# A change to a kernel

A Trainium2 kernel in raw Bass. Each change is traced through the code before it is run; then its result is given, and at the end why.

## The inputs

From the reference program:

~~~python
D_MODEL = 1024
BATCH = 1
SEQ = 512
DEPTH = 2
GRID_W = 64
CTX_LEN = 256
D_MIX = D_MODEL
GROUP_W = D_MIX // 4
HEAD_DIM = 64
NA_HEADS = GROUP_W // HEAD_DIM
NA_WIN_ROWS = 8
NA_WIN_COLS = 16
CONV_CH = GROUP_W
CONV_K = 31
GQA_Q_HEADS = GROUP_W // HEAD_DIM
GQA_KV_HEADS = GQA_Q_HEADS // 2
DIFF_HEADS = 4
DIFF_QK_DIM = GROUP_W // (2 * DIFF_HEADS)
DIFF_V_DIM = 2 * DIFF_QK_DIM
N_EXPERTS = 16
D_EXPERT = D_MODEL
EC_CAPACITY_FACTOR = 2
Q_BLOCK = 128
ROPE_BASE = 10000.0
EPS = 1e-6
IN_SPLITS = (
    NA_HEADS * HEAD_DIM, NA_HEADS * HEAD_DIM, NA_HEADS * HEAD_DIM,
    2 * CONV_CH,
    GQA_Q_HEADS * HEAD_DIM, GQA_KV_HEADS * HEAD_DIM, GQA_KV_HEADS * HEAD_DIM,
    2 * DIFF_HEADS * DIFF_QK_DIM, 2 * DIFF_HEADS * DIFF_QK_DIM, DIFF_HEADS * DIFF_V_DIM,
)
D_IN = sum(IN_SPLITS)
IN_OFFSETS = tuple(int(v) for v in np.cumsum(IN_SPLITS)[:-1])
kernel_name = "hybrid_parallel_group_diffusion_block"
~~~

The reference program's inputs, by name, type and shape:

~~~text
x: float32 [1, 512, 1024]
c: float32 [1, 1024]
ctx: float32 [1, 256, 1024]
c_ctx: float32 [1024]
norm1_g: float32 [2, 1024]
w_mod: float32 [2, 1024, 6144]
b_mod: float32 [2, 6144]
w_in: float32 [2, 1024, 2560]
na_rpb: float32 [2, 4, 15, 31]
conv_dw_w: float32 [2, 31, 256]
conv_dw_b: float32 [2, 256]
conv_ln_g: float32 [2, 256]
conv_ln_b: float32 [2, 256]
conv_pw_w: float32 [2, 256, 256]
conv_pw_b: float32 [2, 256]
gqa_qn_g: float32 [2, 64]
gqa_kn_g: float32 [2, 64]
diff_lq1: float32 [2, 32]
diff_lk1: float32 [2, 32]
diff_lq2: float32 [2, 32]
diff_lk2: float32 [2, 32]
diff_norm_g: float32 [2, 64]
w_out: float32 [2, 1024, 1024]
norm2_g: float32 [2, 1024]
w_router: float32 [2, 1024, 16]
w_gate: float32 [2, 16, 1024, 1024]
w_up: float32 [2, 16, 1024, 1024]
w_down: float32 [2, 16, 1024, 1024]
final_g: float32 [1024]
~~~

## The kernel

This version passes the check below. Parts that the changes do not touch are left out, as marked.

~~~python
from contextlib import ExitStack
import math
import numpy as np
import concourse.bass as bass
from concourse import mybir
F32 = mybir.dt.float32
I32 = mybir.dt.int32
U32 = mybir.dt.uint32
ALU = mybir.AluOpType
ACT = mybir.ActivationFunctionType
AX = mybir.AxisListType
P = 128
D = 1024
KD = D // P
LAT, CTX = 512, 256
TOK = LAT + CTX
TL, TC = LAT // P, CTX // P
LAYERS = 2
# ... lines 19 to 24 left out
E = 16
# ... lines 26 to 28 left out
BLK = 512
MOD_BLOCKS = 6 * D // BLK
IN_BLOCKS = 5
OUT_BLOCKS = D // BLK
PAIRS = E // 2
# ... lines 34 to 67 left out
N_EX, N_PT = 8, 2
PT_AT = WORK_AT
EX_AT = PT_AT + N_PT * 2 * TOK
# ... lines 71 to 73 left out
XT_AT = 4 * D
# ... lines 75 to 92 left out
def program(nc, a, out):
    ctx = ExitStack()
    with ctx:
        def sb(name, shape):
            return ctx.enter_context(nc.sbuf_tensor(name, shape, F32))
# ... lines 98 to 106 left out
        mod = sb("mod", [P, LAYERS, 48, 2])
# ... lines 108 to 113 left out
        rows_l = ctx.enter_context(nc.sbuf_tensor("rows_l", [P, PAIRS], I32))
        rows_c = ctx.enter_context(nc.sbuf_tensor("rows_c", [64, PAIRS], I32))
        add_l = ctx.enter_context(nc.sbuf_tensor("add_l", [64, E], I32))
# ... lines 117 to 122 stand in the diff
        def view(at, *shape, parts=P):
            n = int(np.prod(shape))
            v = arena[0:parts, at:at + n]
            if len(shape) == 2:
                v = v.rearrange("p (a b) -> p a b", b=shape[1])
            if len(shape) == 3:
                v = v.rearrange("p (a b c) -> p a b c", b=shape[1], c=shape[2])
            return v
        def sm(l, name):
            lo, hi = SMALL[name]
            return small[:, l, lo:hi]
        def cst(name, parts=P):
# ... lines 135 to 140 stand in the diff
        val = view(V_AT, 6, 640)
        acc, th, z = view(ACC_AT, 2, ACCW), view(TH_AT, 2, TOK), view(Z_AT, 2, ZW)
        a_raw = arena[:, ACC_AT:ACC_AT + 2 * TOK].rearrange("p (a b) -> p a b", b=TOK)
        tab = view(TAB_AT, 4, LAT)
        tmp = [view(TA_AT, TOK), view(TB_AT, TOK), view(TH_AT, TOK)]
        conv_y = view(Z_AT, 2, TOK)
        hn_tmp = [tmp[0], tmp[1], view(ACC_AT, TOK)]
        rope_tmp = [view(ACC_AT + TOK + i * LAT, LAT) for i in range(2)]
        ex = view(EX_AT, N_EX, TOK)
# ... lines 150 to 158 left out
        slot_l, gate_l, gate_c = view(SLOT_AT, PAIRS), view(SLOT_AT + 8, E), view(SLOT_AT + 24, PAIRS)
        slot_c = view(SLOT_AT + 32, PAIRS)
        iota_of = (view(XT_AT, LAT), iota)
        s_of = (view(XT_AT + LAT, LAT), s_lat)
        s_ctx, yc = view(XC_AT, CTX), view(EX_AT + 3 * TOK, D)
        y_two = u[:, :, :].rearrange("p k t -> p (k t)")[:, 4 * D:6 * D].rearrange("p (e d) -> p e d", d=D)
# ... lines 165 to 170 stand in the diff
        lg = view(LG_AT, 6, E)
        rank_t = view(SLOT_AT + 64, 64, parts=E).bitcast(U32)
        HE_L = (HE_AT, NINTH_AT + KD * BLK)
        he_of = [[view(HE_L[l] + i * KD * 64, KD, 64) for i in range(3 - l)] for l in range(LAYERS)]
        h_tok_of = [[view(at_ + i * 512, 512) for i in range(3 - l)] for l, at_ in enumerate((HTOK_AT, YL_AT))]
        xe_of = [[view(XE_AT + i * KD * 192, KD, 192) for i in range(2)], [view(HE_L[1] + 2 * KD * 64, KD, P)] * 2]
        assert HE_L[1] + 2 * KD * 64 + KD * P <= YL_AT
# ... lines 178 to 189 stand in the diff
                SINCE[n] = n_
                sig[n, 0] = sig[n, 1] = ctx.enter_context(nc.semaphore(n))
        def since(n, l):
            return l * SINCE[n]
        per_layer = "tap e_clear u_st e_s e_g e_xmm e_xev e_gu e_tanh e_h e_dn e_y e_sc e_acc self".split()
# ... lines 195 to 201 left out
        def parts_of(l, second=False):
            both = [(0, LAT, 0), (LAT, CTX, 1)]
            return both[:1] if (l and second) else both
        IN_ORDER = (1, 2, 0, 3, 4)
        MOD_C = MOD_BLOCKS
        STREAM = [("mod", m) for m in range(4)] + [("in", 0, 0)] + [("mod", m) for m in (4, 5)]
        STREAM += [("in", 0, 1)] + [("mod", m) for m in (6, 7)] + [("in", 0, b) for b in (2, 3, 4)]
# ... lines 209 to 215 stand in the diff
            for key in STREAMS[l]:
                at[key] = n_at
                n_at += 1
            at["exp", l] = n_at
            n_at += 12 * PAIRS
        LAST_7 = at["exp", 0] + max(j for j, s in enumerate(EXP_SLOTS[0]) if s == 7)
# ... lines 222 to 247 left out
        P_STEPS = [("blk", 0), v[0], v[1], ("mod", 4), v[2], ("pick", 4), v[3], ("mod", 5), v[4], ("pick", 5), v[5],
# ... lines 249 to 291 left out
        for l in range(LAYERS):
            at_l = Attention()
            at_l.base = dict(totals)
            tiles = [("lat", t) for t in range(TL)] + [("ctx", t) for t in range(TC if l == 0 else 0)]
# ... lines 296 to 327 left out
        def bias_table(l):
            return slots[slot_of[at["bias", l]]].rearrange("p k n -> p (k n)")[:, 0:4 * BIAS_DR * GRID_W]
# ... lines 330 to 332 left out
            q, j, _ = f
            return pair_at(q) + 4.0 / 9.0 * j
# ... lines 335 to 340 stand in the diff
            sp.dma_start(cond[:], a["cond"]).then_inc(sig["loaded"], 16)
            sp.dma_start(const[:], a["const"]).then_inc(sig["loaded"], 16)
# ... lines 343 to 356 left out
            for l in range(LAYERS):
# ... lines 358 to 368 left out
                for j in range(12 * PAIRS):
# ... lines 370 to 376 left out
                    elif j < 10 and s == 6:
                        sp.wait_ge(sig["u_st", l], 16 * (TL + (TC if l == 0 else 0)))
                    elif j < 10 and s in (7, 9):
                        sp.wait_ge(sig["ut_ev", l], since("ut_ev", l) + 2 * (TL + (TC if l == 0 else 0)))
                    fill(at["exp", l] + j, a["w_exp"][l, j // 12, j % 12])
            for k in range(KD):
                sp.wait_ge(sig["fin_out"], k + 1)
# ... lines 384 to 386 left out
        def _(pe):
# ... lines 388 to 396 left out
            def pay():
                while owed:
# ... lines 399 to 405 stand in the diff
                elif m >= 4:
                    pe.wait_ge(sig["mod_ev"], m - 1)
                for k in range(KD):
                    for c in range(2):
                        g = 2 * c + k % 2
                        mm = pe.matmul(ps[32 * g:32 * g + 32, bank, 0:256], cond_w[:, k, :],
                                       w[:, k, 256 * c:256 * c + 256], start=k < 2, stop=k >= KD - 2,
                                       tile_position=(0, 32 * g))
                mm.then_inc(sig["mod_mm"], 1)
                pay()
                owed.append((at["mod", m], sig["mod_mm"], m + 1))
            def mod_pick(m, bank, tok, c0=256):
                pe.wait_ge(sig["mod_cp"], m + 1)
                for x in range(2):
                    mm = pe.matmul(ps[:, bank, c0 + 4 * x:c0 + 4 + 4 * x], tok[:, P * x:P * x + P], cst("pick"),
                                   start=True, stop=True)
                mm.then_inc(sig["mod_pk"], 1)
            def modulation(ms):
                for m in ms:
                    mod_products(m, mod_bank(m))
                    if m > ms[0]:
# ... lines 427 to 451 stand in the diff
                for step in P_STEPS:
                    what = step[0]
                    if what == "blk":
# ... lines 455 to 458 left out
                        if blk == 0:
                            pe.wait_ge(sig["n1_root", l], since("n1_root", l) + 1)
                    elif what == "t":
                        kind, _, ct, _ = T_TILES[step[1]]
                        if nt >= 2:
                            pe.wait_ge(sig["t_ev", l], since("t_ev", l) + nt - 1)
# ... lines 465 to 555 left out
                if l == 0:
                    pe.wait_ge(sig["mod_ev"], MOD_LATE[0])
                at_l, s, s0 = A[l], at_sem, A[l].base
                steps = [(p - 0.57, "scores", p) for p in range(len(at_l.pairs))]
# ... lines 560 to 566 stand in the diff
                        qt, kt, rows, _ = sources(kind, g)
                        if i:
                            pe.wait_ge(s["s_max"], s0["units"] + 2 * i)
# ... lines 570 to 586 left out
                    elif what == "turn":
                        q, j, _ = at_l.fills[i]
                        h0, (where, _), _ = at_l.quads[q]
                        if i >= 4:
# ... lines 591 to 596 stand in the diff
                        for x, y in enumerate(blocks_):
                            p, e = at_l.heads[h0 + y // n]
                            mm = pe.transpose(ps[:, 3 + i % 4, P * x:P * x + P],
                                              ex[:, (2 * p + e) % N_EX, P * (y % n):P * (y % n) + P], cst("ident"))
                        mm.then_inc(s["t_mm"], 1)
                    elif what == "values":
# ... lines 603 to 609 left out
                        for x, kt in enumerate(ktiles):
                            for e in range(2):
                                p, y = at_l.heads[h0 + e]
                                v0 = sources(*at_l.pairs[p][:2])[3][y]
                                c0 = P * (len(ktiles) * e + x)
                                mm = pe.matmul(ps[64 * e:64 * e + 64, 7, 0:P], val[:, kt, v0:v0 + HD], pt[:, i % N_PT, c0:c0 + P],
# ... lines 616 to 624 stand in the diff
                if l == 0:
                    pe.wait_ge(sig["mod_ev"], MOD_N[0])
                for i in range(2):
                    pe.wait_ge(sig["dn_sq", l], since("dn_sq", l) + i + 1)
                    for t0, n, c in wp:
                        mm = pe.matmul(ps[:, 2 * i + c, 0:n], cst("ones_h"), ex[:, i, t0:t0 + n], start=True, stop=True)
# ... lines 631 to 638 left out
                for i in range(KD):
# ... lines 640 to 650 left out
                    pay()
                    if ct == 3:
# ... lines 653 to 665 stand in the diff
                        mod_products(m, 4 + m % 2)
                    pay()
                    for m in MOD_N:
                        mod_pick(m, 4 + m % 2, MOD_TOK["out"][m % 2])
                nt = TL + (TC if l == 0 else 0)
# ... lines 671 to 683 left out
                mm.then_inc(sig["r_mm", l], 1)
                pe.wait_ge(sig["o_ev", l], since("o_ev", l) + 8)
                if l == 0:
                    pe.wait_ge(sig["mod_ev"], MOD_R[0])
                for x in range(2 * nt):
                    if x == UT_FIRST:
                        pe.wait_ge(sig["r_aff", l], since("r_aff", l) + 1)
                        for t in range(nt):
                            mm = pe.transpose(ps[0:E, t // 4, P * (t % 4):P * (t % 4) + P], lg[:, t, :], cst("ident"))
                        mm.then_inc(sig["r_tr", l], 1)
# ... lines 694 to 771 left out
                pe.wait_ge(sig["mod_ev"], 2 * MOD_BLOCKS)
                for pp in range(PAIRS // 2):
                    for half_p in range(2):
                        buf, pair = half_p, 2 * pp + half_p
                        pe.wait_ge(sig["e_xev", l], pp * 8 + (half_p + 1) * 4)
# ... lines 777 to 784 left out
                        def transpose_h(i):
                            pe.wait_ge(sig["e_h", l], pp * (2 * NI) + NI * half_p + i + 1)
# ... lines 787 to 789 left out
                        def scatter(part):
                            if part == 0:
                                pe.wait_ge(sig["e_s", l], pp * 2 + half_p + 1)
                                pe.wait_ge(sig["e_xev", l], min(pair + 2, PAIRS) * 4)
                            pe.wait_ge(sig["e_y", l], DN * pair + DN // 2 * (part + 1))
                            for dt in range(4 * part, 4 * part + 4):
# ... lines 796 to 804 stand in the diff
                            for e in range(2):
                                n = n0 + 2 * x + e
                                w.append(ready(n))
                                if both and x == 0:
                                    pe.wait_ge(sig["e_y", l], pp * (2 * DN) + (DN * half_p + 4 + e))
# ... lines 810 to 815 left out
                            if both:
                                if x == 0:
                                    pe.wait_ge(sig["e_y", l], pp * (2 * DN) + (DN * half_p + 6))
# ... lines 819 to 822 left out
                        for dh in range(2):
                            w = []
                            for i in range(NI):
# ... lines 826 to 839 left out
                                if dn == 1:
                                    for ii in range(1, NI):
                                        transpose_h(ii)
                                    if not both:
                                        pe.wait_ge(sig["e_acc", l], (pp * 2 + half_p) * 8)
# ... lines 845 to 858 left out
                if both:
                    pe.wait_ge(sig["e_s", l], 1)
                    pe.wait_ge(sig["e_y", l], DN * PAIRS + DN // 2)
                    for dt in range(KD):
                        if dt == KD // 2:
                            pe.wait_ge(sig["e_y", l], DN * (PAIRS + 1))
                        pe.wait_ge(sig["e_acc", l], FILLS - 1 + dt)
# ... lines 866 to 875 stand in the diff
            act.activation(cond_t[:], cond[:], ACT.Tanh, scale=0.5).then_inc(sig["cond_tanh"], 1)
            def mod_copy(m, bank, tok):
                act.wait_ge(sig["mod_mm"], m + 1)
# ... lines 879 to 884 stand in the diff
                        if k >= 3:
                            act.wait_ge(sig["n2_add", l], since("n2_add", l) + k - 2)
                        act.activation(ex[:, k % 2 if k else 3, 0:t1], h[:, k, 0:t1], ACT.Square).then_inc(sig["n2_sq", l], 1)
                        continue
                    if k >= 2:
                        act.wait_ge(sig["n1_mm", l], since("n1_mm", l) + k - 1)
                    if l:
                        act.wait_ge(sig["e_acc", l - 1], FILLS + k + 1)
                    act.activation(ex[:, k % 2, 0:t1], h[:, k, 0:t1], ACT.Square).then_inc(sig["n1_sq", l], 1)
                if which == "n2":
# ... lines 895 to 901 stand in the diff
                if which == "n2" and l == 0:
                    for m in MOD_N:
                        mod_copy(m, 4 + m % 2, MOD_TOK["out"][m % 2])
                sh = 0 if which == "n1" else 24
                for t0, n, c in parts:
                    for k in range(KD):
# ... lines 908 to 913 stand in the diff
                    act.wait_ge(sig["lam_dot"], 2 * LAYERS)
                    act.activation(lam[:, 0:4], lam[:, 0:4], ACT.Exp).then_inc(sig["lam_exp"], 1)
                norm("n1", l, parts_of(l))
                act.wait_ge(sig["n1_u", l], since("n1_u", l) + 2 * KD)
                nt = nv = 0
                pc = parts_of(0)[:2 - l]
                wc = pc[-1][0] + pc[-1][1]
                for step in P_STEPS:
                    what = step[0]
                    if what == "t":
# ... lines 924 to 926 left out
                        act.wait_ge(sig["t_mm", l], since("t_mm", l) + nt + 1)
# ... lines 928 to 949 left out
                    elif what == "c_var":
                        act.wait_ge(sig["c_var", l], since("c_var", l) + 1)
                        act.activation(tmp[2][:, 0:wc], bank2(6, wc), ACT.Sqrt,
                                       bias=cst("eps")).then_inc(sig["c_root", l], 1)
# ... lines 954 to 960 left out
                    elif what == "c_pw":
                        co = step[1]
                        act.wait_ge(sig["c_pw", l], since("c_pw", l) + co + 1)
                        act.activation(conv_y[:, co, 0:wc], bank2(6, wc), ACT.Identity, scale=0.5,
                                       bias=sm(l, "pw_b")[:, co:co + 1]).then_inc(sig["c_out", l], 1)
                    elif what == "hn_sq":
                        i = step[1]
                        wd = t_width(l, HN[i][1])
                        act.activation(hn_tmp[i][:, 0:wd], qk[:, HN[i][0], 0:wd], ACT.Square).then_inc(sig["hn_sq", l], 1)
                    elif what == "hn":
# ... lines 971 to 973 left out
                        act.activation(hn_tmp[i][:, 0:wd], bank2(HN_BANK[i], wd), ACT.Sqrt,
                                       bias=cst("eps")).then_inc(sig["hn_root", l], 1)
# ... lines 976 to 980 left out
                last.then_inc(sig["c_y", l], 1)
                at_l, s, s0 = A[l], at_sem, A[l].base
# ... lines 983 to 990 stand in the diff
                                       bias=negmax[:, i % 16:i % 16 + 1],
                                       accum_out=sums[:, i % 16:i % 16 + 1]).then_inc(s["s_exp"], 1)
                    elif what == "turned":
# ... lines 994 to 1007 left out
                for i in range(2):
                    act.activation(ex[:, i, 0:wc], u[:, 6 + i, 0:wc], ACT.Square).then_inc(sig["dn_sq", l], 1)
                for i in range(2):
                    act.wait_ge(sig["dn_mm", l], since("dn_mm", l) + i + 1)
                    act.activation(ex[:, i, 0:wc], bank2(2 * i, wc), ACT.Sqrt, bias=cst("eps")).then_inc(sig["dn_root", l], 1)
                act.wait_ge(sig["dn_done", l], since("dn_done", l) + 2)
                norm("n2", l, parts_of(l, True))
                nt = TL + (TC if l == 0 else 0)
                act.wait_ge(sig["r_cp", l], since("r_cp", l) + 1)
                act.activation(lg[:, 0:nt, :], lg[:, 0:nt, :], ACT.Exp).then_inc(sig["r_exp", l], 1)
                for x in range(2 * nt):
                    if x == UT_FIRST:
                        act.wait_ge(sig["r_tr", l], since("r_tr", l) + 1)
# ... lines 1021 to 1050 left out
                for pp in range(PAIRS // 2):
                    for half_p in range(2):
# ... lines 1053 to 1065 left out
                        def take_y(dh, i):
                            act.wait_ge(sig["e_dn", l], pp * (2 * DN) + DN * half_p + (DN // 2) * dh + i + 1)
                            final = both and 2 * pp + half_p + 1 == PAIRS
# ... lines 1069 to 1104 left out
                        more = 2 * pp + half_p + 1 < PAIRS
                        if more:
                            take_gather(1 - half_p, pp * 2 + half_p + 1, range(2))
                        for i in range(1, NI):
                            take_y(0, i)
                        if more:
# ... lines 1111 to 1123 stand in the diff
            def link(ins, key):
                selfs[key] = selfs.get(key, 0) + 1
                ins.then_inc(sig[key], 1)
                dve.wait_ge(sig[key], selfs[key])
            dve.wait_ge(sig["loaded"], 48)
            for l in range(LAYERS):
                lv = sm(l, "lam").rearrange("p (a b) -> p a b", b=DQ)
                for i in range(2):
                    dve.tensor_tensor_reduce(ex[:, i, 0:DQ], lv[:, 2 * i, :], lv[:, 2 * i + 1, :], 1.0, 0.0, ALU.mult,
                                             ALU.add, lam[:, 2 * l + i:2 * l + i + 1]).then_inc(sig["lam_dot"], 1)
# ... lines 1134 to 1137 left out
            dve.tensor_copy(cond_w[:, :, :].rearrange("p k (r c) -> p k r c", c=2),
                            cond[:].unsqueeze(2).to_broadcast([P, KD, 16, 2])).then_inc(sig["cond_done"], 1)
# ... lines 1140 to 1145 left out
            def mod_copy(m, bank, tok):
                dve.wait_ge(sig["mod_mm"], m + 1)
                dve.tensor_copy(tok, ps[:, bank, 0:256]).then_inc(sig["mod_cp"], 1)
            def mod_add(m, bank, l, j, c0=256):
                dve.wait_ge(sig["mod_pk"], m + 1)
                dve.tensor_tensor(mod[:, l, bass.ds(j * 4, 4), :].rearrange("p (c x) d -> p x c d", x=2),
                                  ps[:, bank, c0:c0 + 8].rearrange("p (x c d) -> p x c d", x=2, c=2),
                                  bm[:, l, bass.ds(j * 4, 4), :].rearrange("p (c x) d -> p x c d", x=2),
                                  ALU.add).then_inc(sig["mod_ev"], 1)
# ... lines 1155 to 1159 left out
            def make_gain(l, i):
                g = sm(l, ("norm1", "norm2")[i]).rearrange("p (k c) -> p k c", c=2)
                dve.scalar_tensor_tensor(gain[:, i, :, :], mod[:, l, 24 * i + 8:24 * i + 16, :], 1.0, g, ALU.add,
                                         ALU.mult).then_inc(sig["gain_done"], 1)
                dve.wait_ge(sig["gain_done"], 2 * l + i + 1)
            def invert(l, part):
                t0, n, c = part
# ... lines 1167 to 1179 stand in the diff
                    dve.wait_ge(sig["n1_root", 0], 1)
                    for part in parts_of(0):
                        invert(0, part)
                    modulation(range(4))
                    dve.wait_ge(sig["mod_ev"], 4)
# ... lines 1185 to 1190 left out
                if l == 0:
                    steps = [x for x in P_STEPS if x[0] in ("mod", "pick")]
# ... lines 1193 to 1198 left out
                dve.wait_ge(sig["z_zero", l], since("z_zero", l) + 1)
                if l == 0:
                    dve.wait_ge(sig["y_zero"], 16)
# ... lines 1202 to 1246 left out
                def head_norm(i):
# ... lines 1248 to 1252 left out
                    dve.scalar_tensor_tensor(qk[:, tile, 0:wd], qk[:, tile, 0:wd], gcol, hn_tmp[i][:, 0:wd], ALU.mult,
                                             ALU.mult).then_inc(sig["hn_done", l], 1)
                def rotate(i):
# ... lines 1256 to 1258 left out
                    dve.tensor_tensor(t, ps[:, 2 * (i % 2), :], tab[:, tb + 1, :], ALU.mult).then_inc(sig["rp_done", l], 1)
                    link(dve.tensor_tensor(qk[:, tile, 0:LAT], qk[:, tile, 0:LAT], tab[:, tb, :], ALU.mult), me)
                    dve.wait_ge(sig["rp_done", l], since("rp_done", l) + i + 1)
                    dve.tensor_tensor(qk[:, tile, 0:LAT], qk[:, tile, 0:LAT], t, ALU.add).then_inc(sig["rp_add", l], 1)
# ... lines 1263 to 1281 left out
                steps = [(u // 2 + 1.05 + 0.01 * (u % 2), "top", u) for u in range(2 * len(at_l.pairs))]
                for p, (kind, _, _, _) in enumerate(at_l.pairs):
# ... lines 1284 to 1290 stand in the diff
                        kind, g, where, t = at_l.pairs[p]
                        dst, low = ex[:, i % N_EX, :], negmax[:, i % 16:i % 16 + 1]
# ... lines 1293 to 1301 left out
                        if kind == "N" and where == "lat":
                            if p < 8:
                                dve.wait_ge(sig["bias_done", l], since("bias_done", l) + 1)
# ... lines 1305 to 1307 left out
                            dve.tensor_tensor_reduce(dst[:, 0:kn], src, bt[:, 2 * g + x, off:off + kn], -1.0, low,
                                                     ALU.add, ALU.min, low).then_inc(s["s_max"], 1)
# ... lines 1310 to 1313 left out
                        if i == 2 * last_biased + 1:
                            dve.wait_ge(s["s_max"], s0["units"] + i + 1)
                            dve.sem_inc(used[slot_of[at["bias", l]]], 1)
                    elif what == "inverse":
                        p, x = i
                        kind = at_l.pairs[p][0]
                        if kind == "D":
# ... lines 1321 to 1327 left out
                            dve.scalar_tensor_tensor(e0, e1, rsum[:, c + 1:c + 2], e0, ALU.mult, ALU.add).then_inc(s["s_rec"], 1)
                        else:
                            c = (2 * p + x) % 16
                            dve.wait_ge(s["s_exp"], s0["units"] + 2 * p + x + 1)
                            dve.reciprocal(rsum[:, c:c + 1], sums[:, c:c + 1]).then_inc(s["s_rec"], 1)
                    elif what == "turned":
                        q, j, _ = at_l.fills[i]
                        dve.wait_ge(s["t_mm"], s0["fills"] + i + 1)
                        if q >= N_PT:
                            dve.wait_ge(s["o_mm"], s0["quads"] + q - N_PT + 1)
# ... lines 1338 to 1346 stand in the diff
                    link(dve.reciprocal(ex[:, i, 0:wc], ex[:, i, 0:wc]), me)
                    dve.scalar_tensor_tensor(u[:, 6 + i, 0:wc], u[:, 6 + i, 0:wc], qn_s[:, 1:2], ex[:, i, 0:wc], ALU.mult,
                                             ALU.mult).then_inc(sig["dn_done", l], 1)
                for i in range(KD):
# ... lines 1351 to 1355 left out
                    if 0 < i < KD - 1:
# ... lines 1357 to 1360 left out
                        dve.tensor_tensor(ex[:, 3, 0:wd], ex[:, 3, 0:wd], ex[:, i % 2, 0:wd], ALU.add).then_inc(sig["n2_add", l], 1)
                dve.wait_ge(sig["o_ev", l], since("o_ev", l) + 8)
                if l == 0:
                    dve.wait_ge(sig["mod_ev"], MOD_N[0])
# ... lines 1365 to 1369 left out
                nt = TL + (TC if l == 0 else 0)
                dve.wait_ge(sig["r_grp", l], since("r_grp", l) + 1)
                dve.tensor_copy(rt[0:16 * nt, :], ps[0:16 * nt, 2, 0:256]).then_inc(sig["r_cpy", l], 1)
                dve.wait_ge(sig["r_mm", l], since("r_mm", l) + 1)
# ... lines 1374 to 1406 left out
                for e in range(2):
                    part = slice(64 * e, 64 * e + 64)
                    last = dve.tensor_copy(rows_l[part, :], ps[part, 3, e:E:2])
                if both:
                    for e in range(2):
                        part = slice(32 * e, 32 * e + 32)
# ... lines 1413 to 1415 left out
                if both:
# ... lines 1417 to 1420 left out
                    for e in range(4):
                        part = slice(32 * e, 32 * e + 32)
                        dve.tensor_copy(gate_c[part, :], ps[part, 3, 3 * tk + 32 + e % 2:3 * tk + 48:2])
                for e in range(2):
                    part = slice(64 * e, 64 * e + 64)
                    dve.tensor_copy(slot_l[part, :], ps[part, 3, e:E:2])
                if both:
                    dve.memset(slot_c[64:P, :], -1.0)
                    for e in range(2):
                        part = slice(32 * e, 32 * e + 32)
# ... lines 1431 to 1435 left out
                if l == 0:
# ... lines 1437 to 1439 left out
                    dve.wait_ge(sig["mod_ev"], 2 * MOD_BLOCKS)
                NI = 3 if both else 2
                h_tok = h_tok_of[l]
                for pp in range(PAIRS // 2):
                    for half_p in range(2):
                        if not both:
                            dve.wait_ge(sig["e_sc", l], (pp * 2 + half_p) * 8)
                            dve.tensor_scalar(s_lat, iota, slot_l[:, bass.ds(pp * 2 + half_p, 1)], None,
                                              ALU.is_equal).then_inc(sig["e_s", l], 1)
                        for i in range(NI):
                            dve.wait_ge(sig["e_tanh", l], pp * (2 * NI) + NI * half_p + i + 1)
                            dve.scalar_tensor_tensor(h_tok[i], h_tok[i], 1.0, ps[:, 2 * i, :], ALU.add,
                                                     ALU.mult).then_inc(sig["tap", l], 1)
                            dve.wait_ge(sig["tap", l], pp * (2 * NI) + (2 * TAPS + NI * half_p + i + 1))
                            if i < 2:
                                dve.wait_ge(sig["e_gu", l], pp * 16 + 8 * half_p + 7 + i)
                            else:
                                dve.wait_ge(sig["e_cgu"], pp * 8 + 4 * half_p + 4)
                            gate = gate_l[:, bass.ds(pp * 4 + 2 * half_p + i, 1)] if i < 2 else gate_c[:, bass.ds(pp * 2 + half_p, 1)]
                            dve.scalar_tensor_tensor(h_tok[i], h_tok[i], gate, ps[:, 2 * i + 1, :], ALU.mult,
                                                     ALU.mult).then_inc(sig["e_h", l], 1)
                        if both and 2 * pp + half_p + 1 == PAIRS:
                            dve.wait_ge(sig["iota_ld"], 16)
                            dve.tensor_scalar(s_of[0], iota_of[0], slot_l[:, PAIRS - 1:PAIRS], None, ALU.is_equal)
                            dve.memset(yc[64:P, :], 0.0)
                            dve.tensor_scalar(s_ctx, iota_of[0][:, 0:CTX], slot_c[:, PAIRS - 1:PAIRS], None,
                                              ALU.is_equal).then_inc(sig["e_s", l], 1)
                        for dt in range(0 if both else KD):
# ... lines 1468 to 1473 stand in the diff
                                                    ALU.mult, ALU.add)
                for n in range(FILLS if both else 0):
# ... lines 1476 to 1481 left out
                    last.then_inc(sig["e_acc", l], 1)
                if both:
                    dve.wait_ge(sig["e_acc", l], FILLS)
                for dt in range(KD if both else 0):
                    dve.wait_ge(sig["e_sc", l], FILLS + dt + 1)
                    add_to(dt, 0, ps[:, 6 + dt % 2, :])
# ... lines 1488 to 1497 stand in the diff
            for l in range(LAYERS):
                pool.wait_ge(sig["n1_pre", l], since("n1_pre", l) + 2 * KD)
                pool.memset(z[:, :, :], 0.0).then_inc(sig["z_zero", l], 1)
                if l == 0:
                    pool.wait_ge(sig["z_zero", l], 1)
                    zeros = arena[:, Z_AT:Z_AT + D].unsqueeze(1).to_broadcast([P, TL + TC, D])
                    pool.dma_start(y_rows.rearrange("(p t) d -> p t d", p=P), zeros).then_inc(sig["y_zero"], 16)
# ... lines 1505 to 1512 left out
                last.then_inc(sig["bias_done", l], 1)
                at_l, s, s0 = A[l], at_sem, A[l].base
                for hd, (p, x) in enumerate(at_l.heads):
# ... lines 1516 to 1519 left out
                    pool.tensor_scalar(e0, e0, rsum[:, c0:c0 + 1], None, ALU.mult).then_inc(s["p_norm"], 1)
                nt = TL + (TC if l == 0 else 0)
                pool.wait_ge(sig["n2_pre", l], since("n2_pre", l) + KD * len(parts_of(l, True)))
# ... lines 1523 to 1670 left out
~~~

## The check

Each version is built for the chip and then run in the instruction-level simulator with its race detector on. The run must end, and the outputs must be finite and agree with the reference within bounds. A version can fail by a data race, a semaphore race, a deadlock, NaN or inf, wrong values, a read of memory that it has not written, or a refusal by the build. The simulator fills memory that was never written with NaN and refuses most reads of bytes that still belong to an earlier tile.

## Change 1, to the kernel above

~~~diff
--- before.py
+++ after.py
@@ -117,6 +117,7 @@
         add_c = ctx.enter_context(nc.sbuf_tensor("add_c", [32, E], I32))
         ranks = ctx.enter_context(nc.sbuf_tensor("ranks", [TK, 64], U32))
         mx6 = sb("mx6", [P, 8])
+        inv_t = mx6
         ps = ctx.enter_context(nc.psum_tensor("ps", [P, 8, 512], F32))
         y_rows = nc.dram_tensor("y_rows", [TOK, D], F32, kind="Internal").ap()
         u_rows = nc.dram_tensor("u_rows", [TOK, D], F32, kind="Internal").ap()
@@ -135,6 +136,8 @@
             lo, hi = CONST[name]
             return const[0:parts, lo:hi]
         psf = ps[:, :, :].rearrange("p b n -> p (b n)")
+        def spread_to(c):
+            return ps[:, 0, CTX:CTX + CTX] if c else ps[:, 1, 0:LAT]
         def bank2(b, n=TOK):
             return psf[:, 512 * b:512 * b + n]
         qk = view(QK_AT, 11, TOK)
@@ -165,6 +168,7 @@
         yrl, yrc = y_two[0:64, :, :], y_two[64:96, :, :]
         y_back = u[:, :, :].rearrange("p k t -> p (k t)").rearrange("p (t d) -> p t d", d=D)
         rt = view(RT_AT, 256)
+        squares = [view(XT_AT + i * LAT, LAT) for i in range(3)]
         MOD_TOK = {"start": [view(EX_AT + 3 * TOK + i * 256, 256) for i in range(4)], "in": [view(TA_AT, 256), view(TB_AT, 256)],
                    "context": [view(MODC_AT + i * 256, 256) for i in range(2)],
                    "out": [view(MODT_AT + i * 256, 256) for i in range(2)]}
@@ -178,12 +182,12 @@
         filled = [ctx.enter_context(nc.semaphore(f"filled{s}")) for s in range(10)]
         used = [ctx.enter_context(nc.semaphore(f"used{s}")) for s in range(10)]
         names = ("loaded x_loaded stored cond_tanh cond_done mod_mm mod_cp mod_pk mod_ev self0 gain_done lam_dot lam_exp fin_mm fin_sq "
-                 "fin_root fin_rinv fin_out y_zero iota_ld y_back e_addl e_addc").split()
+                 "fin_add fin_root fin_rinv fin_rb fin_out y_zero iota_ld y_back e_addl e_addc").split()
         sig = {n: ctx.enter_context(nc.semaphore(n)) for n in names}
         SINCE = {}
         for names_, n_ in (("n1_sq n1_mm n2_sq o_mm o_ev", 8), ("n2_add", 6), ("n2_mm", 1), ("n1_pre n1_u n2_pre n2_u", 16), ("t_mm t_ev", 15),
                            ("v_mm v_ev", 18), ("z_done c_sq c_lin c_tanh c_pw c_out dn_sq dn_mm dn_root dn_done", 2),
-                           ("n1_root n2_root z_zero c_mean c_cent c_var c_root c_act bias_done r_mm r_cp r_exp r_aff r_tr "
+                           ("n1_root n1_inv n1_rb n2_root n2_inv n2_rb z_zero c_mean c_cent c_var c_root c_act bias_done r_mm r_cp r_exp r_aff r_tr "
                             "r_afft r_rank r_ptr r_rows r_slot c_y r_grp r_cpy", 1), ("tables layer_in", 16), ("hn_sq hn_mm hn_root hn_done", 3),
                            ("rp_mm rp_done rp_add", 7),   ("ut_mm ut_ev", 12)):
             for n in names_.split():
@@ -209,7 +213,7 @@
         STREAM += [("bias", 0)] + [("mod", m) for m in range(8, 13)]
         STREAM += [("out", 0, 0), ("out", 0, 1)] + [("mod", m) for m in range(13, 2 * MOD_BLOCKS)]
         STREAMS = [STREAM, [("in", 1, b) for b in range(IN_BLOCKS)] + [("bias", 1)] + [("out", 1, b) for b in range(OUT_BLOCKS)]]
-        EXP_SLOTS = ((2, 3, 6, 7, 1, 4, 5, 0) * 10 + (2, 3, 6, 1, 4, 5, 0) * 2 + (2, 3), (0, 4, 5, 2, 3, 1, 8, 6, 7, 9))
+        EXP_SLOTS = ((2, 3, 6, 7, 1, 4, 5, 0) * 10 + (2, 3, 6, 1, 4, 5, 0) * 2 + (2, 3), (0, 4, 5, 2, 3, 1, 8, 6, 7, 9) + (0, 4, 5, 2, 3, 1, 8, 6, 7) * 10)
         SLOTS = [[0, 1, 2, 3] * 3 + [0, 1, 2, 3, 0, 2, 3, 0, 2, 3, 1, 4, 5, 0, 2, 3, 1, 4, 5, 0], [0, 2, 3, 1, 0, 2, 3, 1]]
         at, n_at = {}, 0
         for l in range(LAYERS):
@@ -335,6 +339,9 @@
         def mod_bank(m):
             return 2 + m if m < 4 else 6 + m % 2
         MOD_LATE = range(8, 13)
+        MOD_FILL = range(8, 12)
+        def late_bank(i):
+            return 5 + i % 2 if MOD_LATE[i] in MOD_FILL else 2
         block = ctx.enter_context(nc.Block())
         @block.sync
         def _(sp):
@@ -399,7 +406,7 @@
                     release(owed.pop(0))
             def mod_products(m, bank):
                 w = ready(at["mod", m])
-                if m in MOD_LATE:
+                if m == MOD_LATE[-1]:
                     pe.wait_ge(sig["mod_ev"], m)
                 elif m >= MOD_R[2]:
                     pe.wait_ge(sig["mod_cp"], m - 1)
@@ -427,25 +434,41 @@
                         mod_pick(m - 1, mod_bank(m - 1), MOD_TOK["start"][(m - 1) % 4])
                 pay()
                 mod_pick(ms[-1], mod_bank(ms[-1]), MOD_TOK["start"][ms[-1] % 4])
-            def norm_sum(which, l, parts, ks=range(KD)):
+            def token_sums(squares, tiles, start, stop):
+                for t in range(tiles):
+                    mm = pe.matmul(ps[:, 0, 4 * t:4 * t + 4], squares[:, P * t:P * t + P], cst("ones_d")[:, 0:4],
+                                   start=start and t == 0, stop=stop and t == tiles - 1)
+                return mm
+            def norm_sum(l, ks=range(KD)):
                 for k in ks:
-                    pe.wait_ge(sig[which + "_sq", l], since(which + "_sq", l) + k + 1)
-                    for t0, n, c in parts:
+                    pe.wait_ge(sig["n1_sq", l], since("n1_sq", l) + k + 1)
+                    if l:
+                        mm = token_sums(ex[:, k % 2, :], TL + TC, k == 0, k == KD - 1)
+                    for t0, n, c in parts_of(0)[:0 if l else 2]:
                         mm = pe.matmul(ps[:, c, 0:n], cst("ones_d"), ex[:, k % 2, t0:t0 + n],
                                        start=k == 0, stop=k == KD - 1)
-                    mm.then_inc(sig[which + "_mm", l], 1)
+                    mm.then_inc(sig["n1_mm", l], 1)
             def final_sum(k):
-                pe.wait_ge(sig["fin_sq"], k + 1)
-                pe.matmul(ps[:, 0, :], cst("ones_d"), ex[:, k % 2, 0:LAT], start=k == 0,
-                          stop=k == KD - 1).then_inc(sig["fin_mm"], 1)
+                if k == KD // 2 - 1:
+                    pe.wait_ge(sig["fin_add"], k)
+                else:
+                    pe.wait_ge(sig["fin_sq"], k + 1)
+                token_sums(squares[0 if k == KD // 2 - 1 else 2 - k % 2], TL, k == KD // 2 - 1, k == KD - 1).then_inc(sig["fin_mm"], 1)
+            def spread(tiles):
+                for t in range(tiles):
+                    mm = pe.transpose(spread_to(t // TL)[:, P * (t % TL):P * (t % TL) + P],
+                                      inv_t[:, t:t + 1].to_broadcast([P, P]), cst("ident"))
+                return mm
             pe.wait_ge(sig["loaded"], 48)
             for l in range(LAYERS):
                 if l == 0:
-                    norm_sum("n1", l, parts_of(l))
+                    norm_sum(l)
                     pe.wait_ge(sig["cond_done"], 1)
                     modulation(range(4))
                 else:
                     pe.wait_ge(sig["e_acc", 0], FILLS + KD)
+                    pe.wait_ge(sig["n1_inv", l], 1)
+                    spread(TL + TC).then_inc(sig["n1_rb", l], 1)
                 nt = nv = 0
                 pc = parts_of(0)[:2 - l]
                 now = None
@@ -560,7 +583,8 @@
                 steps += [(fill_at(f) + 2.54, "turn", i) for i, f in enumerate(at_l.fills)]
                 steps += [(pair_at(q) + 4.8, "values", q) for q in range(len(at_l.quads))]
                 if l == 0:
-                    steps += [(32.3 + 2.5 * x, "mod", x) for x in range(5)] + [(33.3 + 2.5 * x, "pick", x) for x in range(5)]
+                    steps += [(x - 0.45 - 0.07 * (x == 3), "mod", x) for x in range(4)] + [(34.8, "mod", 4)]
+                    steps += [(x + 0.45 + 0.15 * (x == 3), "pick", x) for x in range(4)] + [(35.8, "pick", 4)]
                 for _, what, i in sorted(steps):
                     if what == "scores":
                         kind, g, where, t = at_l.pairs[i]
@@ -591,6 +615,8 @@
                             owner = at_l.fills[i - 4][2]
                             done = evacuated(at_l, i - 4)
                             pe.wait_ge(s["t_act" if owner == "ACT" else "t_dve"], done[0 if owner == "ACT" else 1])
+                        if l == 0 and i in (2, 3):
+                            pe.wait_ge(sig["mod_ev"], MOD_FILL[i] + 1)
                         n = len(quad_tiles(at_l, q))
                         blocks_ = range(4 * j, min(4 * j + 4, 2 * n))
                         pe.wait_ge(s["p_norm"], s0["heads"] + h0 + blocks_[-1] // n + 1)
@@ -616,9 +642,10 @@
                                                start=x == 0, stop=x == len(ktiles) - 1, tile_position=(0, 64 * e))
                         mm.then_inc(s["o_mm"], 1)
                     elif what == "mod":
-                        mod_products(MOD_LATE[i], 2)
+                        mod_products(MOD_LATE[i], late_bank(i))
                     elif what == "pick":
-                        mod_pick(MOD_LATE[i], 2, MOD_TOK["context"][i % 2])
+                        pay()
+                        mod_pick(MOD_LATE[i], late_bank(i), MOD_TOK["context"][i % 2])
                 pay()
                 pe.wait_ge(s["o_ev"], s0["quads"] + len(at_l.quads))
                 wp = parts_of(0)[:2 - l]
@@ -653,13 +680,20 @@
                         owed.append((at["out", l, blk], sig["o_mm", l], since("o_mm", l) + i + 1))
                 pay()
                 pe.wait_ge(sig["n2_add", l], since("n2_add", l) + KD - 2)
-                for t0, n, c in wp:
+                for t0, n, c in wp[:0 if l else 2]:
                     pe.matmul(ps[:, c, 0:n], cst("ones_d"), ex[:, 3, t0:t0 + n], start=True, stop=False)
+                if l:
+                    token_sums(ex[:, 3, :], TL, True, False)
                 pe.wait_ge(sig["n2_sq", l], since("n2_sq", l) + KD)
-                for t0, n, c in wp:
+                for t0, n, c in wp[:0 if l else 2]:
                     mm = pe.matmul(ps[:, c, 0:n], cst("ones_d"), ex[:, (KD - 1) % 2, t0:t0 + n], start=False, stop=True)
+                if l:
+                    mm = token_sums(ex[:, (KD - 1) % 2, :], TL, False, True)
                 mm.then_inc(sig["n2_mm", l], 1)
                 pay()
+                if l:
+                    pe.wait_ge(sig["n2_inv", l], 1)
+                    spread(TL).then_inc(sig["n2_rb", l], 1)
                 if l == 0:
                     pe.wait_ge(sig["o_ev", l], KD)
                     for m in MOD_N:
@@ -796,9 +830,8 @@
                                 pe.wait_ge(sig["e_acc", l], pp * 16 + half_p * 8 + max(dt - 1, 0))
                                 pe.matmul(ps[:, 6 + dt % 2, :], yl[:, P * dt:P * dt + P], s_lat, start=True,
                                           stop=True).then_inc(sig["e_sc", l], 1)
-                                if pair + 1 == PAIRS and part:
-                                    for x in ((), (0, 1), (2, 3), (4,))[dt - 4]:
-                                        final_sum(x)
+                                if pair + 1 == PAIRS and dt >= 5:
+                                    final_sum(dt - 2)
                         for x in range(4):
                             half, gu = x // 2, x % 2
                             w = []
@@ -866,10 +899,12 @@
                         pe.matmul(ps[:, 2 + 2 * (dt % 2), 0:CTX], yc[:, P * dt:P * dt + P], s_ctx, start=True, stop=True)
                         pe.matmul(ps[:, 6 + dt % 2, :], yl[:, P * dt:P * dt + P], s_of[0], start=True,
                                   stop=True).then_inc(sig["e_sc", l], 1)
-                        norm_sum("n1", 1, parts_of(1), {4: (0, 1), 5: (2, 3), 6: (4,), 7: (5,)}.get(dt, ()))
-                    norm_sum("n1", 1, parts_of(1), (6, 7))
-            for k in (KD - 3, KD - 2, KD - 1):
+                        norm_sum(1, {4: (0, 1), 5: (2, 3), 6: (4,), 7: (5,)}.get(dt, ()))
+                    norm_sum(1, (6, 7))
+            for k in (KD - 2, KD - 1):
                 final_sum(k)
+            pe.wait_ge(sig["fin_rinv"], 1)
+            spread(TL).then_inc(sig["fin_rb"], 1)
         @block.scalar
         def _(act):
             act.wait_ge(sig["loaded"], 48)
@@ -879,6 +914,9 @@
                 act.activation(tok, ps[:, bank, 0:256], ACT.Copy).then_inc(sig["mod_cp"], 1)
             def norm(which, l, parts):
                 t1 = parts[-1][0] + parts[-1][1]
+                nt = t1 // P
+                if which == "n1" and l:
+                    act.activation(inv_t[:, 7:8], cst("eps"), ACT.Sqrt)
                 for k in range(KD):
                     if which == "n2":
                         act.wait_ge(sig["o_ev", l], since("o_ev", l) + k + 1)
@@ -895,7 +933,10 @@
                     act.wait_ge(sig["n2_mm", l], since("n2_mm", l) + 1)
                 else:
                     act.wait_ge(sig["n1_mm", l], since("n1_mm", l) + KD)
-                act.activation(ex[:, 2, 0:t1], bank2(0, t1), ACT.Sqrt, bias=cst("eps")).then_inc(sig[which + "_root", l], 1)
+                to, sums_ = ex[:, 2, 0:t1], bank2(0, t1)
+                if l:
+                    to, sums_ = inv_t[:, 0:nt], ps[:, 0, 0:4 * nt].rearrange("p (t x) -> p t x", x=4)[:, :, 0]
+                act.activation(to, sums_, ACT.Sqrt, bias=cst("eps")).then_inc(sig[which + "_root", l], 1)
                 if which == "n1" and l == 0:
                     for m in range(4):
                         mod_copy(m, mod_bank(m), MOD_TOK["start"][m])
@@ -908,6 +949,13 @@
                         act.wait_ge(sig[which + "_pre", l], since(which + "_pre", l) + KD * c + k + 1)
                         act.activation(u[:, k, t0:t0 + n], u[:, k, t0:t0 + n], ACT.Identity,
                                        bias=mod[:, l, sh + k, c:c + 1]).then_inc(sig[which + "_u", l], 1)
+            def final_square(k):
+                act.wait_ge(sig["e_acc", LAYERS - 1], 8 * (PAIRS - 1) + k + 1)
+                if 3 <= k < 6:
+                    act.wait_ge(sig["fin_add"], k - 2)
+                elif k >= 6:
+                    act.wait_ge(sig["fin_mm"], k - 4)
+                act.activation(squares[2 - k % 2 if k else 0], h[:, k, 0:LAT], ACT.Square).then_inc(sig["fin_sq"], 1)
             for l in range(LAYERS):
                 if l == 0:
                     act.wait_ge(sig["x_loaded"], 16)
@@ -983,8 +1031,14 @@
                 steps = [(u // 2 + 1.86 + 0.01 * (u % 2), "exp", u) for u in range(2 * len(at_l.pairs))]
                 steps += [(fill_at(f) + 5.01, "turned", i) for i, f in enumerate(at_l.fills) if f[2] == "ACT"]
                 steps += [(pair_at(q) + 7.61, "out", q) for q in range(len(at_l.quads))]
+                if l == 0:
+                    steps += [(x + 1.865, "mod", x) for x in range(4)]
                 for _, what, i in sorted(steps):
-                    if what == "exp":
+                    if what == "mod":
+                        if i >= 2:
+                            act.wait_ge(sig["mod_pk"], MOD_LATE[i] - 1)
+                        mod_copy(MOD_LATE[i], late_bank(i), MOD_TOK["context"][i % 2])
+                    elif what == "exp":
                         kn = keys(at_l.pairs[i // 2])
                         act.wait_ge(s["s_max"], s0["units"] + i + 1)
                         act.activation(ex[:, i % N_EX, 0:kn], ex[:, i % N_EX, 0:kn], ACT.Exp, scale=-1.0,
@@ -1111,13 +1165,15 @@
                             take_gather(1 - half_p, pp * 2 + half_p + 1, range(2, 4))
                         for i in range(NI):
                             take_y(1, i)
-            for k in range(KD):
-                act.wait_ge(sig["e_acc", LAYERS - 1], 8 * (PAIRS - 1) + k + 1)
-                if k >= 2:
-                    act.wait_ge(sig["fin_mm"], k - 1)
-                act.activation(ex[:, k % 2, 0:LAT], h[:, k, 0:LAT], ACT.Square).then_inc(sig["fin_sq"], 1)
-            act.wait_ge(sig["fin_mm"], KD)
-            act.activation(ex[:, 2, 0:LAT], ps[:, 0, :], ACT.Sqrt, bias=cst("eps")).then_inc(sig["fin_root"], 1)
+                            if not both and not more and i == 0:
+                                act.activation(inv_t[:, 7:8], cst("eps"), ACT.Sqrt)
+                                for k in range(KD // 2):
+                                    final_square(k)
+            for k in range(KD // 2, KD):
+                final_square(k)
+            act.wait_ge(sig["fin_mm"], KD // 2 + 1)
+            act.activation(inv_t[:, 0:TL], ps[:, 0, 0:4 * TL].rearrange("p (t x) -> p t x", x=4)[:, :, 0], ACT.Sqrt,
+                           bias=cst("eps")).then_inc(sig["fin_root"], 1)
         @block.vector
         def _(dve):
             selfs = {}
@@ -1167,13 +1223,18 @@
                 link(dve.reciprocal(ex[:, 2, t0:t0 + n], ex[:, 2, t0:t0 + n]), ("self", l))
             def norm(which, l, parts, inverted=False):
                 dve.wait_ge(sig[which + "_root", l], since(which + "_root", l) + 1)
+                if l:
+                    nt = (parts[-1][0] + parts[-1][1]) // P
+                    dve.reciprocal(inv_t[:, 0:nt], inv_t[:, 0:nt]).then_inc(sig[which + "_inv", l], 1)
+                    dve.wait_ge(sig[which + "_rb", l], 1)
                 i = 0 if which == "n1" else 1
                 for t0, n, c in parts:
-                    if not inverted:
+                    if not inverted and l == 0:
                         invert(l, (t0, n, c))
                     for k in range(KD):
                         dve.scalar_tensor_tensor(u[:, k, t0:t0 + n], h[:, k, t0:t0 + n], gain[:, i, k, c:c + 1],
-                                                 ex[:, 2, t0:t0 + n], ALU.mult, ALU.mult).then_inc(sig[which + "_pre", l], 1)
+                                                 spread_to(c) if l else ex[:, 2, t0:t0 + n], ALU.mult,
+                                                 ALU.mult).then_inc(sig[which + "_pre", l], 1)
             for l in range(LAYERS):
                 me = ("self", l)
                 if l == 0:
@@ -1284,7 +1345,7 @@
                     steps += [(p + 2.31, "inverse", (p, 0))] if kind == "D" else [(p + 1.43 + 0.01 * i, "inverse", (p, i)) for i in range(2)]
                 steps += [(fill_at(f) + 4.76, "turned", i) for i, f in enumerate(at_l.fills) if f[2] == "DVE"]
                 if l == 0:
-                    steps += [(33.6 + 2.5 * x, "mod", x) for x in range(5)] + [(34.6 + 2.5 * x, "pick", x) for x in range(5)]
+                    steps += [(x + 2.07, "pick", x) for x in range(4)] + [(36.1, "mod", 4), (37.1, "pick", 4)]
                 for _, what, i in sorted(steps, key=lambda x: x[0]):
                     if what == "top":
                         p, x = i // 2, i % 2
@@ -1338,9 +1399,9 @@
                         n = P * min(4, 2 * len(quad_tiles(at_l, q)) - 4 * j)
                         dve.tensor_copy(pt[:, q % N_PT, 512 * j:512 * j + n], ps[:, 3 + i % 4, 0:n]).then_inc(s["t_dve"], 1)
                     elif what == "mod":
-                        mod_copy(MOD_LATE[i], 2, MOD_TOK["context"][i % 2])
+                        mod_copy(MOD_LATE[i], late_bank(i), MOD_TOK["context"][i % 2])
                     elif what == "pick":
-                        mod_add(MOD_LATE[i], 2, MOD_LATE[i] // MOD_BLOCKS, MOD_LATE[i] % MOD_BLOCKS)
+                        mod_add(MOD_LATE[i], late_bank(i), MOD_LATE[i] // MOD_BLOCKS, MOD_LATE[i] % MOD_BLOCKS)
                 wc = TOK if l == 0 else LAT
                 for i in range(2):
                     dve.wait_ge(sig["dn_root", l], since("dn_root", l) + i + 1)
@@ -1468,6 +1529,11 @@
                             dve.wait_ge(sig["e_sc", l], pp * 16 + 8 * half_p + dt + 1)
                             dve.scalar_tensor_tensor(h[:, dt, 0:LAT], ps[:, 6 + dt % 2, :], mod[:, l, 40 + dt, 0:1],
                                                      h[:, dt, 0:LAT], ALU.mult, ALU.add).then_inc(sig["e_acc", l], 1)
+                            if 2 * pp + half_p + 1 == PAIRS and 0 < dt < KD // 2:
+                                dve.wait_ge(sig["fin_sq"], dt + 1)
+                                if dt > 1:
+                                    dve.wait_ge(sig["fin_add"], dt - 1)
+                                dve.tensor_tensor(squares[0], squares[0], squares[2 - dt % 2], ALU.add).then_inc(sig["fin_add"], 1)
                 def add_to(dt, c, src):
                     t0, n = ((0, LAT), (LAT, CTX))[c]
                     return dve.scalar_tensor_tensor(h[:, dt, t0:t0 + n], src, mod[:, l, 40 + dt, c:c + 1], h[:, dt, t0:t0 + n],
@@ -1488,10 +1554,10 @@
                     add_to(dt, 1, ps[:, 2 + 2 * (dt % 2), 0:CTX]).then_inc(sig["e_acc", l], 1)
                 dve.wait_ge(sig["e_acc", l], FILLS + KD if both else 8 * PAIRS)
             dve.wait_ge(sig["fin_root"], 1)
-            dve.reciprocal(ex[:, 2, 0:LAT], ex[:, 2, 0:LAT]).then_inc(sig["fin_rinv"], 1)
-            dve.wait_ge(sig["fin_rinv"], 1)
+            dve.reciprocal(inv_t[:, 0:TL], inv_t[:, 0:TL]).then_inc(sig["fin_rinv"], 1)
+            dve.wait_ge(sig["fin_rb"], 1)
             for k in range(KD):
-                dve.scalar_tensor_tensor(u[:, k, 0:LAT], h[:, k, 0:LAT], sm(0, "final")[:, k:k + 1], ex[:, 2, 0:LAT], ALU.mult,
+                dve.scalar_tensor_tensor(u[:, k, 0:LAT], h[:, k, 0:LAT], sm(0, "final")[:, k:k + 1], spread_to(0), ALU.mult,
                                          ALU.mult).then_inc(sig["fin_out"], 1)
         @block.gpsimd
         def _(pool):
~~~

### Trace

1. The hunks in order.
 - `inv_t = mx6`, [P, 8] in SBUF. `spread_to(c)`: bank 1 columns 0:512, or bank 0 columns 256:512. `squares`: three 512-wide views at `XT_AT`.
 - New semaphores `fin_add fin_rb n1_inv n1_rb n2_inv n2_rb`. Layer 1 `EXP_SLOTS` uses slot 9 once.
 - `MOD_FILL`, `late_bank`: banks 5, 6, 5, 6, 2. The `mod_products` wait is changed.
 - PE: `token_sums`, layer 1 `norm_sum`, `final_sum`, `spread`. Late modulation for m=8..11 moves to the start of attention; fills 2 and 3 gain a wait.
 - ACT: a small Sqrt, `final_square`, late `mod_copy`. DVE: layer 1 norms read PSUM, `fin_add` adds, new step times.

2. Layout of the sums. `token_sums` has lhsT `squares[:, P*t:P*t+P]` and rhs `ones_d[:, 0:4]`, so token 128t+p lands at partition p, column 4t. Six tiles end at column 24. Does `start` only at t=0 lose tiles 1 to 5? The Trainium skill's PSUM page says the first matmul clears the bits of the whole bank, and a later one without the flag overwrites where the bit is clear. At k=0, t=1..5 overwrite; at k=1..7 all add. ACT reads column 0 of each four, giving [P, 6] into `inv_t[:, 0:6]`: shapes agree.

3. Spreading. `transpose(out, inv_t[:, t:t+1].to_broadcast([P, P]), ident)` gives out[m, n] = inv[n] on every partition, which is what the row scale needs. For t=0..3 the target is bank 1 columns 0..511; for t=4, 5 bank 0 columns 256..511. `ones_d` already carried the 1/D. DVE reads only one PSUM tensor in `scalar_tensor_tensor`, the legal number.

4. Order of `inv_t` in layer 1. ACT Sqrt raises `n1_root`; DVE waits, takes the reciprocal, raises `n1_inv`; PE waits 1, transposes, raises `n1_rb`; DVE waits 1. The same semaphore object serves both layers, but only `if l:` code increments the four new ones, so 1 is the right count. The router later reuses `mx6` on DVE after `n2_rb`, so PE has finished reading. Column 7, written by the small Sqrt, is not read by the printed norms and comes after layer 0's router.

5. Bank use of the spread. `n2`: PE writes bank 1 after `n2_inv`, which follows all eight `o_ev`. Every `n2_pre` must finish before `r_mm` can, as the router needs `u`. For `n1` in layer 1, DVE reads bank 1 for eight trips and bank 0 for eight more. Could PE's first projection tile write bank 0 or 1 meanwhile? The printed wait there is only `n1_root`, which covers ACT's read. The banks and `n1_u` waits of the v tiles are in lines left out, so this stays an open risk, not a finding.

6. Final squares. ACT k=0 to squares[0]; k=1, 3, 5, 7 to [1]; k=2, 4, 6 to [2]. DVE dt=1 adds [1], dt=2 adds [2], dt=3 adds [1]. Reuse: k=3 waits `fin_add` 1, k=4 waits 2, k=5 waits 3. k=6 waits `fin_mm` 2, the sum of k=4; k=7 waits 3, the sum of k=5. PE's `final_sum(3)` waits `fin_add` 3 and starts the bank. DVE's own chain waits `fin_add` dt-1. All buffers close. ACT's `fin_mm >= KD // 2 + 1` is 5, and the sums are k=3..7, five.

7. Can DVE's new `fin_sq` wait deadlock? At dt=1, `e_acc` is already base+2. PE's scatter dt=3 needs base+2, so part 0 can issue whole. ACT needs `take_y(1, 0)` and then e_acc up to base+4. DVE resumes on `fin_sq` 2, and part 0's matmuls need only `e_y` from the first half. `take_y(1, 1)` comes later and gates only part 1. The exact PE place of `scatter(0)` is left out; no printed wait forms a cycle.

8. Slots. Layer 1 has 10 + 90 = 100 entries for 96 fills, and the first ten are unchanged, so the `j < 10` waits hold. The squares are written in the last pair, long after slot 9's single use, whether or not they overlap it.

9. Late modulation waits. m=8..11 fall to `mod_ev >= m - 1`. m=10 on bank 5 waits 9, so m=8's add has read bank 5. m=11 on bank 6 waits 10, covering m=9. ACT's token buffer: i=2 waits `mod_pk` 9, i=3 waits 10. `mod_cp` passes from DVE to ACT after `mod_ev >= 8`, and back at m=12 after `mod_ev >= 12`; no two increments compete. Bank 6 was read by ACT's `c_out`: PE's pick 0 (0.45) waits for an ACT copy issued after it, ahead of mod 1 (0.55).

10. Does the interleaving lock? PE: scores 1 at 0.43, pick 0 at 0.45, scores 2 at 1.43, pick 1 at 1.45, mod 3 at 2.48, scores 4 at 3.43, pick 3 at 3.6. ACT copy 3 is at 4.865, after exp u=6. DVE adds: 2.07, 3.07, 4.07, 5.07. Add 3 follows top 4 (5.05), which reuses ex slot 0 and so may need quad 0's fills. With at most six tiles, a quad has at most three fills, 0 to 2; fill 2's new wait is `mod_ev` 11, the add at 4.07. Closed.

11. Fill 3 waits `mod_ev` 12, so it must follow pick 3 at 3.6. `fill_at` is `pair_at(q) + 4/9*j`, plus 2.54. If quad 1 sat at 1.0, fill 3 would be at 3.54 and PE would lock. The 4/9 step suggests three fills per 4/3 pair; then fill 3 is near 3.87 and follows. `pair_at` is left out.

12. Weights: m=8..12 are stream positions 14..18 in slots 2, 3, 0, 2, 3. m=11 needs m=8 released, paid in m=9's `pay()`; m=12 needs m=9. Sound. `MODC_AT` is now written at the start of attention; its address is left out, so overlap there is undecided.

13. Weighing. No printed line gives a fault. The riskiest new access is DVE reading banks 0 and 1 during layer 1's `n1`, closed on the producing side by `n1_rb`, with its release resting on unseen waits. The early `MODC_AT` write and fill 3's place are next. The forecast is a pass, a bank race or a lock being the likeliest exceptions.

Verdict before the run: it passes the check (chance of passing: 68 in 100).

### Result

The version passed the check. It also gave the right result on a Trainium2 chip.

## Why change 1 passed

A near version deadlocked:

~~~text
DeadlockException: Deadlock detected!
simulate(): machine quiescent with 42 timeline(s) still parked — deadlock:
  core 0 I-13285: parked on SemWait { wait: SyncWait { sync_type: semaphore, id: 152, ant_name: Some("n1_pre"), wait_mode: sem_ge_imm, wait_value: Some(17), wait_reg: None }, receive_overhead_ns: 8 }
  core 0 I-15332: parked on SemWait { wait: SyncWait { sync_type: semaphore, id: 172, ant_name: Some("n1_rb"), wait_mode: sem_ge_imm, wait_value: Some(2), wait_reg: None }, receive_overhead_ns: 7 }
[cut]
~~~

From that version to this one:

~~~diff
--- before.py
+++ after.py
@@ -468,5 +468,5 @@
                 else:
                     pe.wait_ge(sig["e_acc", 0], FILLS + KD)
-                    pe.wait_ge(sig["n1_inv", l], since("n1_inv", l) + 1)
+                    pe.wait_ge(sig["n1_inv", l], 1)
                     spread(TL + TC).then_inc(sig["n1_rb", l], 1)
                 nt = nv = 0
@@ -693,5 +693,5 @@
                 pay()
                 if l:
-                    pe.wait_ge(sig["n2_inv", l], since("n2_inv", l) + 1)
+                    pe.wait_ge(sig["n2_inv", l], 1)
                     spread(TL).then_inc(sig["n2_rb", l], 1)
                 if l == 0:
@@ -1227,5 +1227,5 @@
                     nt = (parts[-1][0] + parts[-1][1]) // P
                     dve.reciprocal(inv_t[:, 0:nt], inv_t[:, 0:nt]).then_inc(sig[which + "_inv", l], 1)
-                    dve.wait_ge(sig[which + "_rb", l], since(which + "_rb", l) + 1)
+                    dve.wait_ge(sig[which + "_rb", l], 1)
                 i = 0 if which == "n1" else 1
                 for t0, n, c in parts:
~~~

The easiest place to break is the count on the semaphores that exist only in layer 1. Names in `SINCE` share one semaphore between layers (`sig[n, 0] = sig[n, 1]`), and `since(n, l)` returns `l * SINCE[n]`, so in layer 1 it adds `SINCE[n]`, 1 for the four new names, for increments assumed to come from layer 0. `n1_inv`, `n1_rb`, `n2_inv` and `n2_rb` get none there: each increment stands under `if l:` or in PE's `else` branch. Each rises once in all, so `pe.wait_ge(sig["n1_inv", l], 1)` and `dve.wait_ge(sig[which + "_rb", l], 1)` are right.

The near version waited for `since(...) + 1`, which is 2. PE would wait for `n1_inv` 2 while DVE's single reciprocal raises it to 1, so `spread` never issues. The message shows the `n1_rb` wait parked at 2 and a wait on `n1_pre` for 17, ACT's first one in layer 1 (16 + 0 + 0 + 1). The PE wait is likely in the cut part. Even with PE's wait mended, `n1_rb` would stop at 1. The `n2` pair has the same miscount, but that run never reached it. The rule, that a wait may not exceed the increments made, comes from the code and is confirmed by the message.

The trace in hindsight. The forecast was right. Step 4 decided it: only `if l:` code increments the four, "so 1 is the right count". Step 12 is false in "paid in m=9's `pay()`": pick 0 at 0.45 calls `pay()` before m=9's products at 0.55, so m=8 is released by then. Its slots 2, 3, 0, 2, 3 recount correctly. Left-out lines carried step 4's router use of `mx6`, step 5's bank release, step 7's place of `scatter(0)`, step 11's `pair_at` (a guess from the 4/9 step) and step 12's `MODC_AT`. The pass shows no simulated race or lock at any of them; the chip run adds only that its result was right.

To carry over. When a norm step is added to one layer only but its semaphore is shared by both, count the increments from every layer before using a per-layer offset such as `since(n, l)` in the wait.
